# A change to a kernel

A Trainium2 kernel in raw Bass. Each change is traced through the code before it is run; then its result is given, and at the end why.

## The inputs

From the reference program:

~~~python
D_MODEL = 2048
BATCH = 1
SEQ = 256
DEPTH = 2
N_A_LAYERS = DEPTH // 2
N_B_LAYERS = DEPTH - N_A_LAYERS
BLOCK_Q = 128
EPS = 1e-6
SB_HEADS = 16
SB_HEAD_DIM = D_MODEL // SB_HEADS
MLA_HEADS = 16
QK_NOPE = 128
QK_ROPE = 64
V_HEAD = 128
Q_LORA = 512
KV_LORA = 512
ROPE_BASE = 10000.0
PEER_HEADS = 8
N_KEYS = 128
N_EXPERTS = N_KEYS * N_KEYS
PEER_TOPK = 16
PEER_KEY_DIM = 256
PEER_HALF = PEER_KEY_DIM // 2
PEER_CHUNK = 128
kernel_name = 'hybrid_yoco_stickbreak_mla_peer'
_drawn_inputs = setup_inputs
def setup_inputs(seed: int = 0) -> dict:
    key = jax.random.key(seed)
    ks = jax.random.split(key, 24)
    def nrm(k, shape, scale):
        return jax.random.normal(k, shape, jnp.float32) * scale
    def gain(k, shape):
        return 1.0 + 0.01 * jax.random.normal(k, shape, jnp.float32)
    x = jax.random.normal(ks[0], (BATCH, SEQ, D_MODEL), jnp.float32)
    offsets = jax.random.randint(ks[1], (BATCH, 1), 0, 1024, dtype=jnp.int32)
    positions = (jnp.arange(SEQ, dtype=jnp.int32)[None, :] + offsets).astype(jnp.int32)
    return {
        'x': x,
        'positions': positions,
        'sb_norm_g': gain(ks[2], (N_A_LAYERS, D_MODEL)),
        'sb_w_qkv': nrm(ks[3], (N_A_LAYERS, D_MODEL, 3 * SB_HEADS * SB_HEAD_DIM), D_MODEL ** -0.5),
        'sb_w_o': nrm(ks[4], (N_A_LAYERS, SB_HEADS * SB_HEAD_DIM, D_MODEL), (SB_HEADS * SB_HEAD_DIM) ** -0.5),
        'kv_norm_g': gain(ks[5], (D_MODEL,)),
        'mla_w_dkv': nrm(ks[6], (D_MODEL, KV_LORA + QK_ROPE), D_MODEL ** -0.5),
        'mla_kv_latent_g': gain(ks[7], (KV_LORA,)),
        'mla_w_ukv': nrm(ks[8], (KV_LORA, MLA_HEADS * (QK_NOPE + V_HEAD)), KV_LORA ** -0.5),
        'mla_norm_g': gain(ks[9], (N_B_LAYERS, D_MODEL)),
        'mla_w_dq': nrm(ks[10], (N_B_LAYERS, D_MODEL, Q_LORA), D_MODEL ** -0.5),
        'mla_q_latent_g': gain(ks[11], (N_B_LAYERS, Q_LORA)),
        'mla_w_uq': nrm(ks[12], (N_B_LAYERS, Q_LORA, MLA_HEADS * (QK_NOPE + QK_ROPE)), Q_LORA ** -0.5),
        'mla_w_o': nrm(ks[13], (N_B_LAYERS, MLA_HEADS * V_HEAD, D_MODEL), (MLA_HEADS * V_HEAD) ** -0.5),
        'peer_norm_g': gain(ks[14], (DEPTH, D_MODEL)),
        'peer_w_q': nrm(ks[15], (DEPTH, D_MODEL, PEER_HEADS * PEER_KEY_DIM), D_MODEL ** -0.5),
        'peer_keys_1': nrm(ks[16], (DEPTH, PEER_HEADS, N_KEYS, PEER_HALF), PEER_HALF ** -0.5),
        'peer_keys_2': nrm(ks[17], (DEPTH, PEER_HEADS, N_KEYS, PEER_HALF), PEER_HALF ** -0.5),
        'peer_u': nrm(ks[18], (DEPTH, N_EXPERTS, D_MODEL), D_MODEL ** -0.5),
        'peer_v': nrm(ks[19], (DEPTH, N_EXPERTS, D_MODEL), PEER_HEADS ** -0.5),
        'final_norm_g': gain(ks[20], (D_MODEL,)),
    }
def setup_inputs(seed=0):
    import zlib
    import numpy as np
    out = dict(_drawn_inputs(seed))
    spreads = {}
    factors = {'kv_norm_g': 7.324,
     'mla_kv_latent_g': 7.757,
     'mla_norm_g': 8.0,
     'mla_q_latent_g': 8.0,
     'final_norm_g': 5.738}
    for name, (base, spread) in spreads.items():
        noise = np.random.default_rng([zlib.crc32(name.encode()), seed]).standard_normal(out[name].shape)
        drawn = base * np.exp(spread * noise) if base else spread * noise
        out[name] = __import__('jax').numpy.asarray(drawn.astype(out[name].dtype))
    for name, factor in factors.items():
        out[name] = (out[name] * factor).astype(out[name].dtype)
    return out
~~~

## The kernel

This version passes the check below. Parts that the changes do not touch are left out, as marked.

~~~python
from contextlib import ExitStack
import numpy as np
import concourse.bass as bass
from concourse import mybir
F32 = mybir.dt.float32
F32R = mybir.dt.float32r
U32 = mybir.dt.uint32
I32 = mybir.dt.int32
F16 = mybir.dt.float16
BF16 = mybir.dt.bfloat16
ALU = mybir.AluOpType
ACT = mybir.ActivationFunctionType
AX = mybir.AxisListType
P = 128
D = 2048
S = 256
NC_TOK = S // P
KT = D // P
HEADS = 16
# ... lines 20 to 32 left out
TILES = NKEYS
GROUP = 4
# ... lines 35 to 37 left out
STAGED = 2 * GROUP
# ... lines 39 to 61 left out
PHASE_UNITS = [("qk", 32), ("v", 16), ("wo", 16), ("wq0", 16), ("peer0", 2 * TILES),
               ("c", 4), ("rope", 1), ("dq", 4), ("kn", 4), ("uqr", 2), ("uqn", 4), ("mv", 4),
               ("mwo", 16), ("wq1", 16), ("peer1", 2 * TILES)]
PHASE_A = [("qk", 32), ("stick", 16), ("wq0", 16), ("peer0", TILES), ("kr", 1), ("ct", 2),
# ... lines 66 to 76 left out
A0, _ = starts(PHASE_A)
# ... lines 78 to 123 left out
        self.engine, self.semaphore, self.count = engine, semaphore, 0
    def do(self, instruction):
        instruction.then_inc(self.semaphore, 1)
        self.count += 1
    def sync(self):
        self.engine.wait_ge(self.semaphore, self.count)
def build_program(nc, x, x_t, positions, stream, keys, gains, final_g, inv_freq, out):
    with ExitStack() as ctx:
        def sem(name):
            return ctx.enter_context(nc.semaphore(name))
        def sb(name, shape, dt=F32):
            return ctx.enter_context(nc.sbuf_tensor(name, shape, dt))
# ... lines 136 to 163 left out
        qk_t = place("qk_t", 0, [P, 2 * HEADS, S])
# ... lines 165 to 184 left out
        rope_v = place("rope_v", 81, [P, 8 * HALF_ROPE])
        c_tok = place("c_tok", 84.5, [P, NC_TOK, LORA])
        kr_tok = place("kr_tok", 89, [P, NC_TOK, 2 * ROPE])
        kr_raw = place("kr_raw", 90, [ROPE, S])
        kr_t = place("kr_t", 89, [P, 2, S])
        ml_p = place("ml_p", 72, [P, 3, LIVE])
        ml_pt = place("ml_pt", 76.5, [P, ML_TURNED, LIVE])
        ml_stat = place("ml_stat", 88.5, [P, 3, 8])
        keys_sb = place("keys_sb", 0, [P, 2 * PEER_HEADS, NKEYS])
        pq_t = place("pq_t", 48, [P, 2 * PEER_HEADS, S])
        top_v = place("top_v", 10, [P, NC_TOK, PEER_HEADS, 2, TOPK])
        top_i = place("top_i", 12, [P, NC_TOK, PEER_HEADS, 2, TOPK], U32)
        top_f = place("top_f", 14, [P, NC_TOK, PEER_HEADS, 2, TOPK])
        cut = place("cut", 16, [P, NC_TOK, NKEYS])
        cand = place("cand", 17, [P, NC_TOK, TOPK * TOPK])
        cand_cut = place("cand_cut", 19, [P, NC_TOK, TOPK * TOPK])
        sel_v = place("sel_v", 21, [P, NC_TOK, PEER_HEADS, TOPK])
        sel_p = place("sel_p", 22, [P, NC_TOK, PEER_HEADS, TOPK], U32)
        pos_u = place("pos_u", 23, [P, 2, NC_TOK * P], U32)
        pos_f = place("pos_f", 25, [P, 2, NC_TOK * P])
        sel_f = place("sel_f", 27, [P, 3, NC_TOK, P])
        soft = place("soft", 30, [P, 4, NC_TOK * PEER_HEADS])
        match = place("match", 32, [P, TOPK, NC_TOK * P])
        expert = place("expert", 48, [P, NC_TOK, P])
        place_u = place("place_u", 50, [P, NC_TOK, P], U32)
        gate = place("gate", 52, [P, NC_TOK, P])
        zeros = [place(f"zeros{k}", at, [P, GROUP, S]) for k, at in enumerate((60, 73))]
        stage = place("stage", 83, [P, STAGED, S])
        acts = [place(f"acts{i}", 4 * i, [P, GROUP, S]) for i in range(2)]
        w_part = [place(f"w_part{i}", 8 + 4 * i, [P, GROUP, S]) for i in range(2)]
        wa = [place(f"wa{i}", 16 + 8 * i, [P, GROUP, 2, S], F32R) for i in range(2)]
        gain_row = place("gain_row", 0, [P, D])
        xt_in = place("xt_in", 72, [P, KT, S])
        row_junk = [place(f"row_junk{c}", 32 + 20 * c, [P, D]) for c in range(NC_TOK)]
        pos_i = place("pos_i", 40, [P, NC_TOK], I32)
        ang = place("ang", 41, [P, 6, NC_TOK * HALF_ROPE])
        invf = place("invf", 44, [P, HALF_ROPE])
        pos_f32 = place("pos_f32", 45, [P, NC_TOK])
        bank = [ctx.enter_context(nc.psum_tensor(f"bank{i}", [P, 512], F32)) for i in range(8)]
# ... lines 224 to 229 stand in the diff
        ps_out = [[bank[6], bank[7], bank[4], bank[5]], [bank[2], bank[3], bank[0], bank[1]]]
        w_dram = [nc.dram_tensor(f"w_rows{k}", (NKEYS, P, S), F32, kind="Internal").ap() for k in range(2)]
        a_dram = [nc.dram_tensor(f"act_rows{k}", (GROUPS, P, GROUP * S), F32, kind="Internal").ap() for k in range(2)]
        boot = sem("boot")
        gains_in = sem("gains_in")
        xt_landed = [sem(f"xt_landed{i}") for i in range(XT_PIECES)]
        xt_ready = sem("xt_ready")
        inv_ready = sem("inv_ready")
        inv_diag_ready = sem("inv_diag_ready")
        heads_scaled = sem("heads_scaled")
        x_in = [sem(f"x_in{c}") for c in range(NC_TOK)]
        consts = sem("consts")
        raw_in = [sem(f"raw_in{i}") for i in range(RAW_SLOTS)]
        hi_ready = [sem(f"hi_ready{i}") for i in range(HALF_SLOTS)]
        lo_ready = [sem(f"lo_ready{i}") for i in range(HALF_SLOTS)]
        used = [sem(f"used{i}") for i in range(HALF_SLOTS)]
        a_full, a_free = sem("a_full"), sem("a_free")
        b_full, b_free = sem("b_full"), sem("b_free")
        c_full, c_free = sem("c_full"), sem("c_free")
        dve_step = sem("dve_step")
        act_step = sem("act_step")
        stds = sem("stds")
        xn_ready = sem("xn_ready")
        gain_hi = sem("gain_hi")
        angles = sem("angles")
        trig = sem("trig")
        st_log = sem("st_log")
        st_soft = sem("st_soft")
        st_args = sem("st_args")
        st_exp = sem("st_exp")
        ot_hi = sem("ot_hi")
        o_full, o_free = sem("o_full"), sem("o_free")
        kr_ready = sem("kr_ready")
        rope_scaled = sem("rope_scaled")
        qr_ready = sem("qr_ready")
        qr_full = sem("qr_full")
        qr_copied = sem("qr_copied")
        mv_half = sem("mv_half")
        ml_max = sem("ml_max")
# ... lines 269 to 294 left out
        GRANTED = 2
# ... lines 296 to 350 left out
        def _(pool):
# ... lines 352 to 356 left out
            pool.affine_select(out=ident[:], in_=ident[:], compare_op=ALU.not_equal, fill=1.0, base=0,
                               pattern=[[-1, P]], channel_multiplier=1).then_inc(consts, 1)
            pool.wait_ge(consts, 5)
            pool.affine_select(out=neg_upper[:], in_=neg_upper[:], compare_op=ALU.is_ge, fill=NEG, base=0,
                               pattern=[[-1, P]], channel_multiplier=1).then_inc(consts, 1)
            for b in (0, 2):
                pool.affine_select(out=not_below[:, b, :], in_=not_below[:, b, :], compare_op=ALU.is_gt, fill=NEG,
                                   base=0, pattern=[[-1, P]], channel_multiplier=1).then_inc(consts, 1)
            pool.tensor_copy(ident_b[:], ident[:]).then_inc(consts, 1)
            pool.iota(token[:], pattern=[[P, NC_TOK]], base=0, channel_multiplier=1,
# ... lines 367 to 377 left out
            def scatter(layer):
# ... lines 379 to 381 left out
                for h in range(PEER_HEADS):
                    if h >= 1:
                        pool.wait_ge(scattered[h - 1], 16 * NC_TOK * TOPK * (layer + 1))
                    for c in range(NC_TOK):
                        for k in range(TOPK * h, TOPK * (h + 1)):
                            pool.indirect_dma_start(
                                rows, bass.IndirectOffsetOnAxis(ap=place_u[:, c, k:k + 1], axis=0), gate[:, c, k:k + 1],
                                None, compute_op=ALU.add).then_inc(scattered[h], 16)
# ... lines 390 to 398 left out
        def _(act):
# ... lines 400 to 448 left out
            def gains_hi(banks, first, full, fills, k_tiles, col, dst):
                for f in range(k_tiles // 2):
                    act.wait_ge(full, fills + f + 1)
                    for k in range(2):
                        kt = 2 * f + k
                        ins = act.activation(dst[:, kt, 0, :], banks[(first + f) % 2][:, k * S:(k + 1) * S], ACT.Copy,
                                             scale=gain_t[:, col + kt:col + kt + 1])
                    ins.then_inc(gain_hi, 1)
            def copy_heads(dst, h, idx, n, j):
                (_, s, k) = list(halves(n))[j]
                act.wait_ge(used[s], k + 1)
                act.activation(dst[:, h:h + 2, :].rearrange("p h t -> p (h t)"), ps_a[idx % 2][:],
                               ACT.Copy).then_inc(a_free, 1)
# ... lines 462 to 466 left out
            def squares(b_first, q):
                if q == QUARTERS - 2:
                    act.preload_act_table_set("sqrt_and_others")
                act.wait_ge(b_free, GRANTED + b_first + q + 1)
# ... lines 471 to 494 left out
            def store_acts(layer, g):
                act.wait_ge(gelu_done, layer * TILES + GROUP * (g + 1))
                at = GROUP * (g % 2)
                act.dma_start(a_dram[layer][g], stage[:, at:at + GROUP, :].rearrange("p h t -> p (h t)")).then_inc(
# ... lines 499 to 509 left out
            def peer(layer):
                base, out0 = U0[f"peer{layer}"], U0[f"peer{layer}"] + TILES
                a0 = A0[f"peer{layer}"]
                def gelu(t):
                    act.wait_ge(a_free, GRANTED + a0 + t + 1)
                    st = stage[:, t % STAGED, :]
# ... lines 516 to 522 left out
                for j in range(TILES):
                    split_hi(base + j + LEAD)
# ... lines 525 to 584 left out
            for i in range(STEPS):
# ... lines 586 to 591 left out
                if i < HEADS:
                    tmp = st_l[:, i % 2, :]
                    act.wait_ge(a_free, GRANTED + A0["stick"] + i + 1)
# ... lines 595 to 644 left out
            root_mean_square(lambda c: ps_b[B0["c"] % 2][c][:], lambda c: c_tok[:, c, :], LORA, 4,
                             lambda c: stat[:, 12 + c:13 + c])
            split_range(U0["rope"] + LEAD, U0["dq"] + 2 + LEAD)
            gains_hi(ps_a, A0["ct"], a_full, AF0["ct"], LT, G_LKV, c_t)
# ... lines 649 to 651 left out
            root_mean_square(lambda c: ps_b[B0["dq"] % 2][c][:], lambda c: c_tok[:, c, :], LORA, 8,
                             lambda c: stat[:, 12 + c:13 + c])
            for n in range(4):
                for j in range(2):
                    if (n, j) == (1, 1):
                        gains_hi(ps_c, C0["cqt"], c_full, C0["cqt"], LT, G_LQ, cq_t)
                    copy_heads(kn_t, 4 * n + 2 * j, A0["kn"] + 2 * n + j, U0["kn"] + n, j)
# ... lines 659 to 661 left out
            for j in range(2):
                copy_heads(qn_t, 2 * j, A0["uqn"] + j, U0["uqn"], j)
                split_hi(U0["uqn"] + LEAD, parts=(j,))
            def latent_hi(h):
                act.wait_ge(mo_full, h + 1)
                act.activation(ot_t[:, 0, h, :], ps_a[h % 2][:, 0:S], ACT.Copy).then_inc(mo_hi, 1)
            for s in range(ML_SLOTS):
# ... lines 669 to 676 left out
                if j == 0 and 1 <= nb <= 4:
                    unit_done(act, n - 1)
                    act.activation(mv_tok[:, 1, 512 * (nb - 1):512 * nb], ps_b[0][1][:], ACT.Copy).then_inc(mv_half, 1)
# ... lines 680 to 698 left out
                    act.activation(ml_pt[:, h % ML_TURNED, :], ps_turned[h % 2][:, 0:LIVE],
                                   ACT.Copy).then_inc(ml_copied, 1)
                if n < U0["mv"]:
                    q = n - U0["uqn"]
                    copy_heads(qn_t, 4 * q + 2 * j, A0["uqn"] + 2 * q + j, n, j)
                split_hi(n + LEAD, parts=(j,))
            output_product("mwo", "rows_p1", G_P1, begun=3)
            routing(1)
            peer(1)
            for c in range(NC_TOK):
                for q in range(QUARTERS):
                    at = slice(512 * q, 512 * (q + 1))
                    act.wait_ge(v_added, 2 * QUARTERS + c * QUARTERS + q + 1)
                    steps.do(act.activation(xn[:, c, at], x_res[:, c, at], ACT.Square,
                                            accum_out=square_parts[:, c, q:q + 1]))
                steps.sync()
                steps.do(act.activation(act_t[:, 0, 0, 0:QUARTERS], square_parts[:, c, :], ACT.Copy,
                                        accum_out=stat[:, c:c + 1]))
                steps.sync()
                act.activation(stat[:, c:c + 1], stat[:, c:c + 1], ACT.Sqrt, bias=eps_t[:, 0:1],
                               scale=1.0 / D).then_inc(stds, 1)
        @block.vector
        def _(dve):
            steps = Steps(dve, dve_step)
            def split_lo(n0, parts=(0, 1)):
                for j, s, k in halves(n0):
                    if not gpsimd_takes(n0, s) and n0 < N_UNITS and j in parts:
                        dve.wait_ge(hi_ready[s], k + 1)
                        half = raw[:, n0 % RAW_SLOTS, j * HALF:(j + 1) * HALF]
                        pieces = gain_pieces(n0, j)
                        if pieces is None:
                            dve.tensor_tensor(lo[:, s, :], half, hi[:, s, :].bitcast(F32),
                                              ALU.subtract).then_inc(lo_ready[s], 1)
                        else:
                            for col, at in pieces:
                                ins = dve.scalar_tensor_tensor(
                                    out=lo[:, s, at], in0=half[:, at], scalar=gain_t[:, col:col + 1],
                                    in1=hi[:, s, at].bitcast(F32), op0=ALU.mult, op1=ALU.subtract)
                            ins.then_inc(lo_ready[s], 1)
# ... lines 738 to 746 stand in the diff
                dve.wait_ge(stds, k + 1)
                inv = stat[:, col + 2:col + 2 + NC_TOK]
                steps.do(dve.reciprocal(inv, stat[:, col:col + NC_TOK]))
                steps.sync()
                for c in range(NC_TOK):
                    ins = dve.tensor_scalar(dst(c), rows(c), stat[:, col + 2 + c:col + 3 + c], None, ALU.mult)
                ins.then_inc(done, 1)
            def inverse(k):
                dve.wait_ge(stds, k + 1)
                dve.reciprocal(stat[:, 2:2 + NC_TOK], stat[:, 0:NC_TOK]).then_inc(inv_ready, 1)
            def spread_inverse(n):
                dve.wait_ge(inv_ready, n)
                for c in range(NC_TOK):
                    ins = dve.tensor_scalar(inv_diag[:, c, :], ident[:], stat[:, 2 + c:3 + c], None, ALU.mult)
                ins.then_inc(inv_diag_ready, 1)
            def inverse_row(phase):
                idx = C0[phase]
                dve.wait_ge(c_full, idx + 1)
                dve.tensor_copy(inv_row[:], ps_c[idx % 2][:, 0:S]).then_inc(c_free, 1)
                dve.wait_ge(c_free, GRANTED + idx + 1)
            def xt_lo(f):
                gain_count[0] += 1
                dve.wait_ge(gain_hi, gain_count[0])
                for kt in (2 * f, 2 * f + 1):
                    ins = dve.scalar_tensor_tensor(
                        out=act_t[:, kt, 1, :], in0=xt_in[:, kt, :], scalar=gain_t[:, G_SB + kt:G_SB + kt + 1],
                        in1=act_t[:, kt, 0, :].bitcast(F32), op0=ALU.mult, op1=ALU.subtract)
                ins.then_inc(xt_ready, 1)
            def rows_lo(phase, f, col):
                idx = C0[phase] + f
                gain_count[0] += 1
                dve.wait_ge(gain_hi, gain_count[0])
                if col is None:
                    dve.tensor_tensor(act_t[:, 2 * f:2 * f + 2, 1, :],
                                      ps_c[idx % 2][:].rearrange("p (k t) -> p k t", k=2),
                                      act_t[:, 2 * f:2 * f + 2, 0, :].bitcast(F32), ALU.subtract).then_inc(c_free, 1)
                    return
                for k in range(2):
                    kt = 2 * f + k
# ... lines 786 to 791 left out
            def gains_lo(banks, first, freed, k_tiles, col, dst):
                for f in range(k_tiles // 2):
                    gain_count[0] += 1
                    dve.wait_ge(gain_hi, gain_count[0])
                    for k in range(2):
                        kt = 2 * f + k
                        ins = dve.scalar_tensor_tensor(
                            out=dst[:, kt, 1, :], in0=banks[(first + f) % 2][:, k * S:(k + 1) * S],
                            scalar=gain_t[:, col + kt:col + kt + 1], in1=dst[:, kt, 0, :].bitcast(F32),
                            op0=ALU.mult, op1=ALU.subtract)
                    ins.then_inc(freed, 1)
            def copy_half_block(dst, col, last):
                unit_done(dve, last)
                dve.tensor_copy(dst[:, 0, col:col + 512], ps_b[0][0][:]).then_inc(b_free, 1)
            def scale_block(idx, dst, col, last):
                unit_done(dve, last)
                for c in range(NC_TOK):
                    ins = dve.tensor_scalar(dst[:, c, col:col + 512], ps_b[idx % 2][c][:], stat[:, 2 + c:3 + c], None,
                                            ALU.mult)
                ins.then_inc(b_free, 1)
            def add_block(idx, col, last):
                unit_done(dve, last)
                for c in range(NC_TOK):
                    r = x_res[:, c, col:col + 512]
                    ins = dve.tensor_tensor(r, r, ps_b[idx % 2][c][:], ALU.add)
# ... lines 817 to 830 left out
            def rotate_key(src, dst):
# ... lines 832 to 834 left out
                one, two = src[:, :, 0:HALF_ROPE], src[:, :, HALF_ROPE:ROPE]
                for x_, y_, where, op in ((one, two, 0, ALU.subtract), (two, one, HALF_ROPE, ALU.add)):
# ... lines 837 to 842 left out
                for c in range(NC_TOK):
                    ins = dve.tensor_scalar(dst[:, c, :].rearrange("p (w f) -> p w f", w=2),
# ... lines 845 to 848 left out
            def rotate(src, dst, c, heads):
# ... lines 850 to 853 left out
                one, two = src[:, :, 0:HALF_ROPE], src[:, :, HALF_ROPE:ROPE]
                for x_, y_, where, op in ((one, two, 0, ALU.subtract), (two, one, HALF_ROPE, ALU.add)):
# ... lines 856 to 858 left out
                    steps.do(dve.tensor_tensor(dst[:, :, where:where + HALF_ROPE], u, v, op))
                    steps.sync()
            def top16(src, values, indices, cut_at, released=None):
                for c in range(NC_TOK):
                    steps.do(dve.max(values(c)[:, 0:8], src(c)))
                steps.sync()
                for c in range(NC_TOK):
                    steps.do(dve.match_replace(cut_at(c), values(c)[:, 0:8], src(c), -3e38))
                for c in range(NC_TOK):
                    ins = dve.max_index(indices(c)[:, 0:8], values(c)[:, 0:8], src(c))
# ... lines 869 to 878 left out
            def route_unit(layer, u):
# ... lines 880 to 888 left out
                for c in range(NC_TOK):
                    steps.do(dve.tensor_tensor(
                        cand[:, c, :].rearrange("p (a b) -> p a b", a=TOPK),
                        top_v[:, c, h, 0, :].unsqueeze(2).to_broadcast([P, TOPK, TOPK]),
                        top_v[:, c, h, 1, :].unsqueeze(1).to_broadcast([P, TOPK, TOPK]), ALU.add))
# ... lines 894 to 897 left out
            def start_decoding(layer):
                steps.sync()
                dve.wait_ge(c_free, GRANTED + C0[f"wq{layer}"] + 2 * PEER_HEADS)
# ... lines 901 to 922 left out
            def sum_places(w, c):
                steps.sync()
                steps.do(dve.tensor_reduce(sel_f[:, w, c, :],
                                           match[:, :, c * P:(c + 1) * P].rearrange("p k s -> p s k"), AX.X, ALU.add))
            def finish_softmax(layer):
# ... lines 928 to 931 left out
                for c in range(NC_TOK):
                    steps.do(dve.scalar_tensor_tensor(out=expert[:, c, :], in0=sel_f[:, 0, c, :], scalar=float(NKEYS),
                                                      in1=sel_f[:, 1, c, :], op0=ALU.mult, op1=ALU.add))
                steps.do(dve.tensor_reduce(soft[:, 0, 0:n], e, AX.X, ALU.add))
                steps.sync()
                steps.do(dve.reciprocal(soft[:, 1, 0:n], soft[:, 0, 0:n]))
                steps.sync()
                for c in range(NC_TOK):
                    dve.tensor_scalar(place_u[:, c, :], expert[:, c, :], float(S), token[:, c:c + 1], ALU.mult, ALU.add)
                dve.tensor_tensor(gate[:].rearrange("p c (h k) -> p (c h) k", k=TOPK), e,
                                  soft[:, 1, 0:n].unsqueeze(2).to_broadcast([P, n, TOPK]), ALU.mult).then_inc(sel_ready, 1)
            def route_step(layer, i):
                n, r = divmod(i - ROUTE_AT, 3)
                if 0 <= n < PEER_HEADS:
                    if r < 2:
                        route_unit(layer, 2 * n + r)
                    else:
                        route_pairs(n)
                n = i - DECODE_AT
                if n == 0:
                    start_decoding(layer)
                elif 1 <= n <= 12:
                    w, r = divmod(n - 1, 6)
                    if r < 4:
                        decode(w, 4 * r, 4 * r + 4)
                    else:
                        sum_places(w, r - 4)
                elif n == 13:
                    finish_softmax(layer)
            def peer(layer):
                base, out0 = U0[f"peer{layer}"], U0[f"peer{layer}"] + TILES
                a0 = A0[f"peer{layer}"]
                def weigh(g):
                    dve.wait_ge(aw_in[g % 2], 32 * (layer * (GROUPS // 2) + g // 2 + 1))
                    dve.tensor_tensor(acts[g % 2][:], acts[g % 2][:], w_part[g % 2][:], ALU.mult).then_inc(weighted, 1)
                def coefficients_lo(g):
                    dve.wait_ge(wa_hi, layer * GROUPS + g + 1)
                    dve.tensor_tensor(wa[g % 2][:, :, 1, :], acts[g % 2][:], wa[g % 2][:, :, 0, :].bitcast(F32),
                                      ALU.subtract).then_inc(wa_lo, 1)
                def sum_tile(t):
                    unit_done(dve, base + t)
                    g = t // GROUP
# ... lines 974 to 980 stand in the diff
                        if i == 0:
                            weigh(g + 1)
                        elif i == 2:
                            coefficients_lo(g + 1)
                for j in range(TILES):
                    split_lo(base + j + LEAD)
                    sum_tile(j)
                    route_step(layer, 2 * PEER_HEADS + j)
                    if j >= TILES - GROUP:
                        prepare(j - TILES)
                for t in range(TILES):
                    if t < TILES - (1 if layer else LEAD):
                        split_lo(out0 + t + LEAD)
                    prepare(t)
                if layer == 1:
                    for c in range(NC_TOK):
                        dve.wait_ge(rows_done, c + 1)
                        for q in range(QUARTERS):
                            r = x_res[:, c, 512 * q:512 * (q + 1)]
                            dve.tensor_tensor(r, r, ps_out[c][q][:], ALU.add).then_inc(v_added, 1)
                    return
            def add_columns(q):
                if q % 2 == 0:
                    dve.wait_ge(cols_done, q // 2 + 1)
                else:
                    _, s, k = list(halves(U0["peer0"] + 2 * TILES - 1))[q // 2]
                    dve.wait_ge(used[s], k + 1)
                for c in range(NC_TOK):
                    r = x_res[:, c, 512 * q:512 * (q + 1)]
                    dve.tensor_tensor(r, r, ps_out[c][q][:], ALU.add).then_inc(v_added, 1)
            def routing(layer):
                w0, a0 = U0[f"wq{layer}"], A0[f"wq{layer}"]
                for u in range(2 * PEER_HEADS):
                    if u == 0:
                        inverse(5 if layer else 1)
                        spread_inverse(4 if layer else 2)
                    split_lo(w0 + u + LEAD)
                    unit_done(dve, w0 + u)
                    sum_halves(pq_t[:, u, :], a0 + u)
                    if u == 1:
                        inverse_row(f"inv_p{layer}")
                    route_step(layer, u)
            for s in (a_free, b_free, c_free):
                dve.sem_inc(s, GRANTED)
            dve.memset(eps_t[:], EPS).then_inc(dve_consts, 1)
            for f in range(KT // 2):
                xt_lo(f)
                if f == 1:
                    split_lo(0)
            split_lo(1)
            def rope_angles(turn_of):
                if turn_of == 0:
                    dve.wait_ge(boot, 32)
                    steps.do(dve.tensor_copy(pos_f32[:], pos_i[:]))
                    steps.sync()
                    for c in range(NC_TOK):
                        steps.do(dve.tensor_scalar(ang[:, 0, c * HALF_ROPE:(c + 1) * HALF_ROPE], invf[:],
                                                   pos_f32[:, c:c + 1], None, ALU.mult))
                    steps.sync()
                shift, where = ((0.0, 4), (0.25, 5))[turn_of]
                steps.do(dve.tensor_scalar(ang[:, 1, :], ang[:, 0, :], 1.0 / (2 * np.pi), shift, ALU.mult, ALU.add))
                steps.sync()
                steps.do(dve.tensor_scalar(ang[:, 1, :], ang[:, 1, :], ROUND, ROUND, ALU.add, ALU.subtract))
                steps.sync()
                src = ang[:, 0, :]
                for n, part in enumerate(TWO_PI_PARTS):
                    dst = ang[:, 2 + n % 2, :]
                    steps.do(dve.scalar_tensor_tensor(out=dst, in0=ang[:, 1, :], scalar=-part, in1=src,
                                                      op0=ALU.mult, op1=ALU.add))
                    steps.sync()
                    src = dst
                steps.do(dve.tensor_scalar(ang[:, where, :], src, 2 * np.pi * shift, None, ALU.add))
                steps.sync()
                steps.do(dve.tensor_scalar(ang[:, where, :], ang[:, where, :], PI_BELOW, -PI_BELOW, ALU.min, ALU.max))
                steps.sync()
                if turn_of == 1:
                    dve.sem_inc(angles, 1)
            for h in range(2 * HEADS):
                split_lo(h + LEAD)
                unit_done(dve, h)
# ... lines 1061 to 1067 stand in the diff
                    spread_inverse(1)
                    inverse_row("inv_sb")
                    dve.wait_ge(a_free, GRANTED + A0["qk"] + UNSCALED)
                    for g in range(UNSCALED):
                        dve.tensor_tensor(qk_t[:, g, :], qk_t[:, g, :], inv_row[:], ALU.mult).then_inc(heads_scaled, 1)
                if h in (ANGLES_AT, ANGLES_AT + 2):
                    rope_angles((h - ANGLES_AT) // 2)
            dve.wait_ge(trig, 2)
            dve.wait_ge(zeroed[0], 16 * ZERO_STORES)
            def head_lo(h):
                dve.wait_ge(ot_hi, h + 1)
                dve.tensor_tensor(ot_t[:, 1, h, :], ps_head[:, 0:S], ot_t[:, 0, h, :].bitcast(F32),
                                  ALU.subtract).then_inc(o_free, 1)
            for i in range(STEPS):
                n = U0["v"] + i
                if head_at_start(i) is not None:
                    head_lo(head_at_start(i))
                if i % 4 == 0 and 0 < i <= HEADS:
                    nb = i // 4 - 1
                    scale_block(B0["v"] + nb, v_tok, 512 * nb, n - 1)
                sp_, arg = st_sp[:, i % 3, :], st_arg[:, i % 3, :]
                if i < HEADS:
                    ps = ps_a[(A0["stick"] + i) % 2][:, 0:LIVE]
                    dve.wait_ge(a_full, AF0["stick"] + i + 1)
                    if i >= 3:
                        dve.wait_ge(st_exp, i - 2)
                    dve.scalar_tensor_tensor(out=arg, in0=ps, scalar=SB_SCALE,
                                             in1=not_below[:].rearrange("p b q -> p (b q)"), op0=ALU.mult,
                                             op1=ALU.add).then_inc(a_free, 1)
                    dve.wait_ge(a_free, GRANTED + A0["stick"] + i + 1)
                    steps.do(dve.tensor_scalar(sp_, arg, 0.0, None, ALU.max))
                split_lo(n + LEAD, parts=(0,))
                if head_at_middle(i) is not None:
                    head_lo(head_at_middle(i))
                if i < HEADS:
                    steps.sync()
                    dve.wait_ge(st_log, i + 1)
                    tmp = st_l[:, i % 2, :]
                    for lo_col, hi_col in ((0, P), (P, LIVE)):
                        back = slice(hi_col - 1, lo_col - 1 if lo_col else None, -1)
                        ins = dve.tensor_tensor_scan(sp_[:, back], sp_[:, back], tmp[:, back], 0.0, ALU.add, ALU.add)
# ... lines 1109 to 1150 left out
            scale_rows(3, lambda c: ps_b[c_idx % 2][c][:], lambda c: c_tok[:, c, :], 4, xn_ready)
# ... lines 1152 to 1155 left out
            dve.tensor_reduce(kr_raw[:], ps_a[A0["kr"] % 2][0:ROPE, :].rearrange("p (w t) -> p t w", w=2), AX.X,
                              ALU.add).then_inc(a_free, 1)
            split_lo(U0["dq"] + LEAD)
            split_lo(U0["dq"] + 1 + LEAD)
            gains_lo(ps_a, A0["ct"], a_free, LT, G_LKV, c_t)
# ... lines 1161 to 1166 left out
            scale_rows(4, lambda c: ps_b[d_idx % 2][c][:], lambda c: c_tok[:, c, :], 8, xn_ready)
# ... lines 1168 to 1181 left out
            for nb in range(2):
# ... lines 1183 to 1185 left out
                for c in range(NC_TOK):
                    rotate(ps_b[idx % 2][c][:].rearrange("p (h f) -> p h f", f=ROPE),
# ... lines 1188 to 1191 left out
            def latent_lo(h):
                dve.wait_ge(mo_hi, h + 1)
                dve.tensor_tensor(ot_t[:, 1, h, :], ps_a[h % 2][:, 0:S], ot_t[:, 0, h, :].bitcast(F32),
                                  ALU.subtract).then_inc(mo_free, 1)
            for s in range(ML_SLOTS):
# ... lines 1197 to 1202 left out
                if h is not None:
                    ps, m_ = ps_c[h % 2], ml_stat[:, h % 3, :]
                    dve.wait_ge(ml_scored, h + 1)
                    steps.do(dve.tensor_reduce(m_[:, 0:1], ps[:, 0:P], AX.X, ALU.max))
                    steps.do(dve.tensor_reduce(m_[:, 1:2], ps[:, P:LIVE], AX.X, ALU.max))
# ... lines 1208 to 1235 left out
        def _(pe):
# ... lines 1237 to 1253 left out
            def weights_by_features(n0, ps, middle=None, rows=None):
                for j in range(2):
                    if j and middle:
                        middle()
                    feature_half(n0, j, ps, j == 0, rows)
            def unit_a(n0, idx, middle=None, rows=None):
                pe.wait_ge(a_free, idx + 1)
                weights_by_features(n0, ps_a[idx % 2], middle, rows)
            def tokens_by_columns(n0, pair, act, kt0, kt_end, width=512, k_tiles=2, middle=None):
                for j, s, k in halves(n0):
                    pe.wait_ge(lo_ready[s], k + 1)
                    if middle:
                        middle(j)
# ... lines 1267 to 1276 left out
            def block_b(n0, idx, act, n_units, middle=lambda u, j: None):
                pe.wait_ge(b_free, idx + 1)
                for u in range(n_units):
                    tokens_by_columns(n0 + u, ps_b[idx % 2], act, 4 * u, 4 * n_units, middle=lambda j: middle(u, j))
# ... lines 1281 to 1300 left out
            def turn_block(phase, b_phase, q):
                pe.wait_ge(b_free, GRANTED + B0[b_phase] + q + 1)
# ... lines 1303 to 1311 left out
            def output_product(phase, rows_phase, first_block=lambda u, j: None):
                for q in range(QUARTERS):
                    def middle(u, j):
# ... lines 1315 to 1318 left out
                    block_b(U0[phase] + 4 * q, B0[phase] + q, by_head, 4, middle)
            def head_products(n0, a0, act, middle=lambda j: None):
                for j, s, k in halves(n0):
                    pe.wait_ge(lo_ready[s], k + 1)
                    middle(j)
                    idx = a0 + j
                    pe.wait_ge(a_free, idx + 1)
                    for m in range(2):
                        o = ps_a[idx % 2][:, m * S:(m + 1) * S]
# ... lines 1328 to 1339 left out
            def keys_product(layer, u):
                idx = C0[f"wq{layer}"] + u
                pe.wait_ge(a_free, GRANTED + A0[f"wq{layer}"] + u + 1)
# ... lines 1343 to 1351 left out
            def routing(layer):
                rows_phase, b_phase = f"rows_p{layer}", "mwo" if layer else "wo"
                n0, a0 = U0[f"wq{layer}"], A0[f"wq{layer}"]
                for j in range(2):
                    for i in range(2):
                        if j == 0:
                            pe.wait_ge(a_free, a0 + i + 1)
                        feature_half(n0 + i, j, ps_a[(a0 + i) % 2], i == 0,
                                     (c_free, GRANTED + C0[rows_phase]) if i == 0 else None)
# ... lines 1361 to 1363 left out
                for i in range(2, 2 * PEER_HEADS):
                    u = key_unit(i)
                    middle = (lambda u=u: keys_product(layer, u)) if u is not None else None
                    unit_a(n0 + i, a0 + i, middle=middle)
            def turn_kv(f):
                pe.wait_ge(v_added, 2 * (f // 2 + 1))
                if f == 1:
                    pe.wait_ge(v_added, 2 * NC_TOK)
                turn_x("rows_kv", f)
            def last_columns(out0):
                tiles = (TILES - 2, TILES - 1)
                for q in range(QUARTERS):
                    j, at = q // 2, slice(512 * (q % 2), 512 * (q % 2 + 1))
                    for t in tiles:
                        g, i = divmod(t, GROUP)
                        _, s, k = list(halves(out0 + t))[j]
                        pe.wait_ge(lo_ready[s], k + 1)
                        for c in range(NC_TOK):
                            a_hi, a_lo = (wa[g % 2][:, i, w, c * P:(c + 1) * P] for w in range(2))
                            o = ps_out[c][q][:]
                            mm(o, a_hi, hi[:, s, at], start=False, stop=False)
                            mm(o, a_hi, lo[:, s, at], start=False, stop=False)
                            ins = mm(o, a_lo, hi[:, s, at], start=False, stop=(t == TILES - 1))
                        if q % 2 == 1:
                            ins.then_inc(used[s], 1)
                        elif t == TILES - 1:
                            ins.then_inc(cols_done, 1)
                        if (q, t) == (QUARTERS - 1, TILES - 2):
                            turn_kv(3)
                    if q == 1:
                        turn_kv(0)
                    elif q == 2:
                        turn_kv(1)
                        turn_kv(2)
            def peer(layer):
                base, out0 = U0[f"peer{layer}"], U0[f"peer{layer}"] + TILES
                a0 = A0[f"peer{layer}"]
                def out_unit(t):
                    g, i = divmod(t, GROUP)
                    if i == 0:
                        pe.wait_ge(wa_lo, layer * GROUPS + g + 1)
                    first, last = t == 0, t == TILES - 1
# ... lines 1406 to 1412 stand in the diff
                            for o, at in cols:
                                mm(o[:], a_hi, hi[:, s, at], start=first, stop=False)
                            for o, at in cols:
                                mm(o[:], a_hi, lo[:, s, at], start=False, stop=False)
                            for o, at in cols:
                                ins = mm(o[:], a_lo, hi[:, s, at], start=False, stop=last)
                        ins.then_inc(used[s], 1)
                for j in range(TILES):
# ... lines 1421 to 1427 stand in the diff
                    g, i = divmod(t, GROUP)
                    for j, s, k in halves(out0 + t):
                        pe.wait_ge(lo_ready[s], k + 1)
                    for c in range(NC_TOK):
                        a_hi, a_lo = (wa[g % 2][:, i, w, c * P:(c + 1) * P] for w in range(2))
                        for j, s, k in halves(out0 + t):
                            cols = [(ps_out[c][2 * j + q], slice(512 * q, 512 * (q + 1))) for q in range(2)]
                            for o, at in cols:
                                mm(o[:], a_hi, hi[:, s, at], start=False, stop=False)
                            for o, at in cols:
                                mm(o[:], a_hi, lo[:, s, at], start=False, stop=False)
                            for o, at in cols:
                                ins = mm(o[:], a_lo, hi[:, s, at], start=False, stop=True)
                        ins.then_inc(rows_done, 1)
                if layer == 0:
                    for t in range(TILES - 2):
                        out_unit(t)
                    last_columns(out0)
                    return
                for t in range(TILES - 1):
                    out_unit(t)
                last_unit()
            for h in range(2 * HEADS):
                middle = None
                if h == UNSCALED:
                    pe.wait_ge(consts, N_CONSTS)
                    middle = lambda: spread_inverse("inv_sb", 1)
                unit_a(h, A0["qk"] + h, middle=middle, rows=(xt_ready, 0) if h == 0 else None)
            def scores(h):
                idx = A0["stick"] + h
                if h == 0:
                    pe.wait_ge(heads_scaled, UNSCALED)
                    pe.wait_ge(a_free, GRANTED + A0["qk"] + 2 * HEADS)
                pe.wait_ge(a_free, idx + 1)
                qh, kh = qk_t[:, h, :], qk_t[:, HEADS + h, :]
                mm(ps_a[idx % 2][:, 0:P], qh[:, 0:P], kh[:, 0:P], start=True, stop=True)
                mm(ps_a[idx % 2][:, P:LIVE], qh[:, P:S], kh, start=True, stop=True).then_inc(a_full, 1)
            def turn_weights(g):
                pe.wait_ge(c_free, GRANTED + C0["stick"] + g)
                pe.wait_ge(st_exp, g + 1)
# ... lines 1468 to 1471 left out
            def head_out(h):
                pe.wait_ge(b_free, GRANTED + B0["v"] + h // 4 + 1)
                pe.wait_ge(c_free, GRANTED + C0["stick"] + h + 1)
# ... lines 1475 to 1499 left out
            def kv_rows(u, j):
# ... lines 1501 to 1503 left out
                pe.wait_ge(c_free, GRANTED + C0["rows_kv"] + f + 1)
            block_b(U0["c"], B0["c"], by_k_tile(act_t), 4, kv_rows)
            n, idx = U0["rope"], A0["kr"]
            (_, s0, k0), (_, s1, k1) = halves(n)
            ps = ps_a[idx % 2]
            pe.wait_ge(a_free, idx + 1)
# ... lines 1510 to 1520 left out
            def turn_rope():
                idx = C0["krk"]
                pe.wait_ge(c_free, idx + 1)
                pe.wait_ge(a_free, GRANTED + A0["kr"] + 1)
# ... lines 1525 to 1528 left out
            def latent_rows(u, j):
                if (u, j) == (2, 0):
                    pe.wait_ge(xn_ready, 1)
                    turn_rows(c_tok, LT, A0["ct"], ps_a, a_free, a_full)
# ... lines 1533 to 1535 left out
            pe.wait_ge(a_free, GRANTED + A0["kn"])
# ... lines 1537 to 1543 left out
            for n in range(4):
                head_products(U0["kn"] + n, A0["kn"] + 2 * n, c_t, lambda j: key_turns(n, j))
            pe.wait_ge(c_free, GRANTED + C0["cqt"] + 2)
            for nb in range(2):
                block_b(U0["uqr"] + nb, B0["uqr"] + nb, by_k_tile(cq_t), 1)
            def latent_scores(h):
                pe.wait_ge(a_free, GRANTED + A0["uqn"] + h // 2 + 1)
# ... lines 1551 to 1570 left out
            def latent_out(h):
                if h == 0:
                    pe.wait_ge(a_free, GRANTED + A0["uqn"] + 8)
                if h >= 2:
                    pe.wait_ge(mo_free, h - 1)
                pe.wait_ge(b_free, GRANTED + B0["mv"] + h // 4 + 1)
                pe.wait_ge(mv_half, h // 4 + 1)
                pe.wait_ge(ml_copied, h + 1)
                head_outputs(ps_a[h % 2], mo_full, h, mv_tok, ml_pt[:, h % ML_TURNED, :])
            def latent_slot(s):
                if s >= ML_SLOTS:
                    return
                if s == ML_LAG:
                    pe.wait_ge(b_free, GRANTED + B0["uqr"] + 2)
# ... lines 1585 to 1595 left out
            for n in range(4):
                head_products(U0["uqn"] + n, A0["uqn"] + 2 * n, cq_t,
                              lambda j: latent_slot(2 * (n - 1) + j) if n > 0 else None)
            for nb in range(4):
                n, idx = U0["mv"] + nb, B0["mv"] + nb
                def value_slot(j):
                    latent_slot(2 * (n - U0["uqn"] - 1) + j)
                    if j == 0:
                        pe.wait_ge(b_free, GRANTED + idx)
                        if nb > 0:
                            pe.wait_ge(mv_half, nb)
                tokens_by_columns(n, ps_b[0], by_k_tile(c_t), 0, 4, middle=value_slot)
            def first_latent_outputs(u, j):
                latent_slot(2 * (U0["mwo"] + u - U0["uqn"] - 1) + j)
                if j == 0 and u == 0:
                    pe.wait_ge(b_free, GRANTED + B0["mwo"])
# ... lines 1612 to 1628 left out
def kernel(**inputs):
# ... lines 1630 to 1638 left out
    parts = {
        "qk": unit_features(qkv[:, :2 * D]), "v": unit_columns(qkv[:, 2 * D:]), "wo": unit_columns(a["sb_w_o"][0]),
# ... lines 1641 to 1647 left out
    for name, count in PHASE_UNITS:
        dst = stream[U0[name]:U0[name] + count]
        if name in parts:
            dst[:] = parts[name]
        else:
            layer = int(name[-1])
            unit_experts(dst, a["peer_u"][layer], a["peer_v"][layer])
# ... lines 1655 to 1672 left out
~~~

## The check

Each version is built for the chip and then run in the instruction-level simulator with its race detector on. The run must end, and the outputs must be finite and agree with the reference within bounds. A version can fail by a data race, a semaphore race, a deadlock, NaN or inf, wrong values, a read of memory that it has not written, or a refusal by the build. The simulator fills memory that was never written with NaN and refuses most reads of bytes that still belong to an earlier tile. The race detector takes semaphore waits and drains, with what follows from them, as order. Queue order serves between TensorE's matmuls and transposes, except in the row-tile case below; on another engine it does not order a compute instruction's write after an earlier compute instruction's read, whatever the distance. It also counts as data races, when nothing orders them, two engines on one PSUM bank and 32-partition quadrant, reads included; two matmuls from different row tiles of one tiling mode into one bank and quadrant; and two Pool instructions in which different Q7 cores both read or both write the same 16 partitions, the cores being counted from each operand's start partition. A wait on an engine's compute instruction covers its earlier compute instructions. Most reads of SBUF or PSUM bytes last written under another tensor's name are refused, padding included.

## Change 1, to the kernel above

~~~diff
--- before.py
+++ after.py
@@ -224,6 +224,7 @@
         ps_a = bank[0:2]
         ps_b = [bank[2:4], bank[4:6]]
         ps_c = bank[6:8]
+        ps_hidden = bank[0:4]
         ps_sums, ps_head = bank[6], bank[7]
         ps_turned = bank[4:6]
         ps_rope = bank[2:6]
@@ -738,9 +739,9 @@
             def sum_halves(dst, idx):
                 dve.tensor_reduce(dst, ps_a[idx % 2][:].rearrange("p (w t) -> p t w", w=2), AX.X,
                                   ALU.add).then_inc(a_free, 1)
-            def scaled_sum(dst, idx, sums):
+            def scaled_sum(dst, idx, sums, src):
                 total = sums[idx % 2][:, 0:S]
-                steps.do(dve.tensor_reduce(total, ps_a[idx % 2][:].rearrange("p (w t) -> p t w", w=2), AX.X, ALU.add))
+                steps.do(dve.tensor_reduce(total, src[:].rearrange("p (w t) -> p t w", w=2), AX.X, ALU.add))
                 steps.sync()
                 dve.tensor_tensor(dst, total, inv_row[:], ALU.mult).then_inc(a_free, 1)
             def scale_rows(k, rows, dst, col, done):
@@ -974,7 +975,7 @@
                     uses = layer * (GROUPS // 2) + g // 2
                     if t % GROUP == 0 and uses > 0:
                         dve.wait_ge(a_stored[g % 2], 16 * uses)
-                    scaled_sum(stage[:, t % STAGED, :], a0 + t, ps_b[1])
+                    scaled_sum(stage[:, t % STAGED, :], a0 + t, ps_b[1], ps_hidden[(a0 % 2 + t) % 4])
                 def prepare(t):
                     g, i = divmod(t, GROUP)
                     if g + 1 < GROUPS:
@@ -1061,7 +1062,7 @@
                 if h < UNSCALED:
                     sum_halves(qk_t[:, h, :], A0["qk"] + h)
                 else:
-                    scaled_sum(qk_t[:, h, :], A0["qk"] + h, ps_b[1])
+                    scaled_sum(qk_t[:, h, :], A0["qk"] + h, ps_b[1], ps_a[(A0["qk"] + h) % 2])
                 if h == UNSCALED - 1:
                     dve.wait_ge(consts, N_CONSTS)
                     inverse(0)
@@ -1406,7 +1407,7 @@
                     for j, s, k in halves(out0 + t):
                         pe.wait_ge(lo_ready[s], k + 1)
                         for c in range(NC_TOK):
-                            if t == 0 and j == 1 and c == 0:
+                            if t == 0 and j == 0 and c == 1:
                                 pe.wait_ge(a_free, GRANTED + a0 + TILES)
                             a_hi, a_lo = (wa[g % 2][:, i, w, c * P:(c + 1) * P] for w in range(2))
                             cols = [(ps_out[c][2 * j + q], slice(512 * q, 512 * (q + 1))) for q in range(2)]
@@ -1421,7 +1422,8 @@
                     u, middle = key_unit(2 * PEER_HEADS + j), None
                     if u is not None:
                         middle = lambda u=u: keys_product(layer, u)
-                    unit_a(base + j, a0 + j, middle=middle)
+                    pe.wait_ge(a_free, a0 + j + 1 if j < 4 else GRANTED + a0 + j - 4 + 1)
+                    weights_by_features(base + j, ps_hidden[(a0 % 2 + j) % 4], middle)
                 pe.wait_ge(c_free, GRANTED + C0[f"wq{layer}"] + 2 * PEER_HEADS)
                 def last_unit():
                     t = TILES - 1
~~~

### Trace

1. The hunks, in order.
 - Hunk 1 adds `ps_hidden = bank[0:4]`, an alias over `ps_a` (banks 0, 1) and `ps_b[0]` (banks 2, 3).
 - Hunk 2 gives `scaled_sum` a source operand. The total still goes to `sums[idx % 2]`.
 - Hunk 3 makes `sum_tile` read `ps_hidden[(a0 % 2 + t) % 4]`, with totals in `ps_b[1]` (banks 4, 5).
 - Hunk 4 passes the old `ps_a` bank explicitly in the qk phase.
 - Hunk 5 moves PE's wait for all hidden tiles from (t 0, j 1, c 0) to (t 0, j 0, c 1).
 - Hunk 6 replaces `unit_a` with its own `a_free` wait and `weights_by_features` into the rotating four banks.

2. Names and shapes. Each entry of `bank` is a [P, 512] F32 PSUM tensor, so `src[:].rearrange("p (w t) -> p t w", w=2)` gives [P, 256, 2], as before. The reduction has one PSUM input and the multiply has `total` in PSUM and `inv_row` in SBUF, so the limit of one PSUM tensor input holds. Both visible callers of `scaled_sum` pass four arguments. `weights_by_features(n0, ps, middle=None, rows=None)` takes `middle` third, which matches the new call. The qk call reads `ps_a[(A0["qk"] + h) % 2]`, the same bank that `unit_a(h, A0["qk"] + h, ...)` writes.

3. Do writer and reader name the same bank? PE uses `ps_hidden[(a0 % 2 + j) % 4]` and DVE uses `(a0 % 2 + t) % 4`. With a0 even, tiles 0, 1, 2, 3, 4 sit in 0, 1, 2, 3, 0; tile 64 in 0; tile 127 in 3. With a0 odd they sit in 1, 2, 3, 0, 1, with 64 in 1 and 127 in 0. The expressions agree for either parity.

4. Can PE overwrite a tile not yet summed? `a_free` begins at GRANTED = 2 and gains one per released unit. For j = 4 the wait is 2 + a0 + 1 = a0 + 3, hence a0 + 1 releases, which includes tile 0. For j = 64 it is a0 + 63, hence a0 + 61 releases, tiles 0 to 60, and bank reuse needs tile 60. For j = 127 it is a0 + 126, hence a0 + 124 releases, through tile 123, the one needed. The increment sits on the final `tensor_tensor`. The reduction before it on DVE is drained by `steps.sync()`, so the release covers the read of the hidden bank.

5. The first trips enter banks with earlier users. For even a0, j = 0 takes bank 0, last held by unit a0 - 2. The wait a0 + 1 means a0 - 1 releases, which covers it. j = 1 takes bank 1, held by a0 - 1; the wait a0 + 2 gives a0 releases, enough. For odd a0, j = 0 takes bank 1, held by a0 - 2, covered in the same way. Bank 0 is reached at j = 3 with wait a0 + 4, far past the release of a0 - 1.

6. Who used banks 2 and 3 before? They are `ps_b[0]`, filled by the `wo` or `mwo` blocks and read by DVE in `add_block`. Is that read ordered before the new write? PE enters bank 2 at j = 2 (even) or j = 1 (odd), after at least a0 releases. These include all sixteen `wq` sums, done by DVE in `routing`. The quarters are added into `x_res` before the normalised routing can take its statistics: `squares` waits on `b_free` for each quarter and `inverse` then waits on `stds`. A wait on a DVE compute instruction covers its earlier compute instructions, so the block reads are closed. The earlier ACT copy from `ps_b[0][1]` precedes `mwo`; PE waits for `mv_half` up to 4 through `latent_out`, for head 12 onward.

7. Does anything else touch 0 to 3 while hidden tiles run? `keys_product` belongs to the C phase, in banks 6 and 7. The DVE totals go to 4 and 5. `gelu(t)` takes `st = stage[...]` after `a_free` passes; its remaining lines are left out, but the printed part points to SBUF. While DVE reduces tile t, PE may write t+1, t+2 or t+3, all in other banks. `unit_done(dve, base + t)` holds the read until PE has finished tile t.

8. The switch to output. `ps_out[0]` is 6, 7, 4, 5 and `ps_out[1]` is 2, 3, 0, 1. For t = 0 the order is:
 - (j 0, c 0) writes 6, 7, after PE's wait on `c_free`.
 - (j 0, c 1) writes 2, 3, now behind `a_free >= GRANTED + a0 + TILES`.
 - (j 1, c 0) writes 4, 5, and (j 1, c 1) writes 0, 1, later on PE.
 All 128 sums, with their reads of 0 to 3 and of the totals in 4, 5, are behind that wait. At its old place banks 2 and 3 would have been exposed; the moved line closes this.

9. Could the earlier wait close a cycle? It now precedes the `used` increment for the first half of out0. DVE's last sum needs `unit_done(dve, base + 127)`, finished by PE before `out_unit(0)`. It also comes after `split_lo(base + 127 + LEAD)`. The startup pairs `split_lo(0)`, `split_lo(1)` with `split_lo(h + LEAD)`, so LEAD is 2 and this is unit out0 + 1. With at least four half slots its halves reuse those of out0 - 1 or earlier, already released. With three slots, its second half would need out0's first half, and PE would stop for ever. HALF_SLOTS stands in lines left out, so this cannot be closed fully; two units of lead fit four halves. `wa_lo` for group 0 is issued by DVE after sum 126 and does not need any output matmul.

10. Does greater PE lead damage SBUF? PE only reads `hi`, `lo` and `act_t`, and each half waits on `lo_ready[s]`. Slot reuse is governed by `used[s]`, whose increments still come in PE order. `stage` is written by DVE alone at `t % STAGED`, and its `a_stored` wait is unchanged. `keys_product` keeps its own waits. In the peer phase only DVE increments `a_free`, so lower thresholds for j = 4 and 5 than at j = 3 meet no rival increments.

11. Accumulation bits. `feature_half(..., j == 0, ...)` still starts each tile with a start matmul, which clears the bank, so stale bits in 2 and 3 from earlier phases do not matter. The output banks begin with `start=first` at t = 0.

12. Weighing. No fault follows from the printed lines. The riskiest new access is PE's first output write into banks 2, 3 while DVE may still be summing tiles there; `if t == 0 and j == 0 and c == 1:` with its `a_free` wait closes it. The remaining doubt is the unseen slot count in step 9. The forecast is that the version passes.

Verdict before the run: it passes the check (chance of passing: 87 in 100).

### Result

The version passed the check. It also gave the right result on a Trainium2 chip.

## Why change 1 passed

A near version failed with a data race:

~~~text
PsumBankConflict: PSUM bank conflict (core 0): DVE READ(bank0) and the earlier PE WRITE(bank0) both use PSUM bank 0, partitions 0-31, and nothing orders them: the earlier instruction is PE instruction #11649 and engine DVE is only synchronized with PE instructions through #11630.
Prior Instruction I-27975 :  PE Matmult out=[dt.float32@bank0_set:[[512, 128], [1, 256]]] in=[dt.float32r@act_t_set+5120:[[8192, 128], [1, 256]], dt.float32r@lo_set+3328:[[4096, 128], [1, 128]]] start_tensor_calc=False stop_tensor_calc=False tile_size=(128, 128) tile_position=(0, 0) 
[cut]
~~~

From that version to this one:

~~~diff
--- before.py
+++ after.py
@@ -976,5 +976,5 @@
                     if t % GROUP == 0 and uses > 0:
                         dve.wait_ge(a_stored[g % 2], 16 * uses)
-                    scaled_sum(stage[:, t % STAGED, :], a0 + t, ps_b[1], ps_hidden[t % 4])
+                    scaled_sum(stage[:, t % STAGED, :], a0 + t, ps_b[1], ps_hidden[(a0 % 2 + t) % 4])
                 def prepare(t):
                     g, i = divmod(t, GROUP)
@@ -1424,5 +1424,5 @@
                         middle = lambda u=u: keys_product(layer, u)
                     pe.wait_ge(a_free, a0 + j + 1 if j < 4 else GRANTED + a0 + j - 4 + 1)
-                    weights_by_features(base + j, ps_hidden[j % 4], middle)
+                    weights_by_features(base + j, ps_hidden[(a0 % 2 + j) % 4], middle)
                 pe.wait_ge(c_free, GRANTED + C0[f"wq{layer}"] + 2 * PEER_HEADS)
                 def last_unit():
~~~

The delicate place is entry into the rotation. The preceding `wq` units alternate by `idx % 2`, so unit a0 - 1 is in bank (a0 - 1) % 2. For j = 0 the wait `a0 + j + 1` minus GRANTED = 2 proves only a0 - 1 releases, through unit a0 - 2. Of banks 0 and 1, tile 0 may therefore enter only the bank of a0 - 2, which is a0 % 2. `ps_hidden[(a0 % 2 + j) % 4]` gives that bank for both parities.

The near version used `ps_hidden[j % 4]`. With a0 odd, tile 0 went to bank 0, where unit a0 - 1 could still be unsummed. The message shows this: a DVE read and PE instruction #11649 writing bank 0, with DVE synchronized only through #11630. That the read is `sum_halves` of the last `wq` unit is likely; the message does not name its line. The printed `PHASE_A` puts peer0 at 64, which is even, so the offset matters for layer 1.

The rule comes from the code's release count. The message, and the PSUM page of the Trainium skill, make unordered access by two engines to one bank and quadrant a conflict. From j = 4, `GRANTED + a0 + j - 4 + 1` proves tile j - 4 released.

The trace in hindsight. The forecast was right. Step 5 decided it: j = 0 is matched to unit a0 - 2 for both parities, the exact point on which the near version fails. Two side remarks, both in step 10, are false. It says that `stage` is written by DVE alone, yet `gelu` on ACT takes `st = stage[:, t % STAGED, :]` and `store_acts` stores `stage` only after `gelu_done`, so ACT must write its result there too; the unchanged `a_stored` wait still guards the reuse. Step 10 also says "lower thresholds for j = 4 and 5 than at j = 3"; the values are a0 + 3, a0 + 4 and a0 + 4, so j = 5 is equal. The conclusion about `a_free` stands. Step 9 inferred LEAD and left HALF_SLOTS open; the pass shows that no deadlock arose. Step 7 leaned on left-out `gelu` lines, and no conflict was reported there.

To carry over. When a two-bank rotation is widened to four while the entry waits keep their two-deep count, check for each starting parity that the first tile enters the bank whose last user that wait proves released.
